# A change to a kernel

A Trainium2 kernel in raw Bass. Each change is traced through the code before it is run; then its result is given, and at the end why.

## The inputs

From the reference program:

~~~python
D_MODEL = 1024
BATCH = 1
SEQ = 512
DEPTH = 2
HEAD_DIM = 64
N_HEADS = D_MODEL // HEAD_DIM
HEADS_PER_MIXER = N_HEADS // 4
GROUP_W = HEADS_PER_MIXER * HEAD_DIM
D_MIX = 4 * GROUP_W
D_FF = 2816
Q_BLOCK = 128
ROPE_THETA = 10000.0
LN_EPS = 1e-5
NORM_EPS = 1e-6
NEG = -1e30
DIFF_QK_DIM = HEAD_DIM // 2
GDN_CONV = 4
GDN_CHUNK = 64
CMP_BLOCK = 32
CMP_STRIDE = 16
CMP_HIDDEN = 256
SLC_BLOCK = 64
SLC_TOPN = 16
WINDOW = 512
FORCE = 1e4
PROJ_SIZES = ((HEADS_PER_MIXER * DIFF_QK_DIM,) * 4 + (GROUP_W,)
              + (GROUP_W,) * 4 + (HEADS_PER_MIXER,) * 2
              + (GROUP_W,) + (HEAD_DIM,) * 6 + (3 * HEADS_PER_MIXER,)
              + (GROUP_W,) * 3)
P_TOTAL = sum(PROJ_SIZES)
kernel_name = 'hybrid_parallel_head_groups_block'
~~~

The reference program's inputs, by name, type and shape:

~~~text
x: float32 [1, 512, 1024]
w_in: float32 [2, 1024, 3220]
w_out: float32 [2, 1024, 1024]
ffn1_w_gu: float32 [2, 1024, 5632]
ffn1_w_down: float32 [2, 2816, 1024]
ffn2_w_gu: float32 [2, 1024, 5632]
ffn2_w_down: float32 [2, 2816, 1024]
ln1_g: float32 [2, 1024]
ln1_b: float32 [2, 1024]
ln2_g: float32 [2, 1024]
ln2_b: float32 [2, 1024]
ln3_g: float32 [2, 1024]
ln3_b: float32 [2, 1024]
diff_lam_q1: float32 [2, 32]
diff_lam_k1: float32 [2, 32]
diff_lam_q2: float32 [2, 32]
diff_lam_k2: float32 [2, 32]
diff_subln_g: float32 [2, 64]
gdn_conv_w: float32 [2, 4, 768]
gdn_a_log: float32 [2, 4]
gdn_dt_bias: float32 [2, 4]
gdn_norm_g: float32 [2, 64]
nsa_pe_k: float32 [2, 32, 64]
nsa_pe_v: float32 [2, 32, 64]
nsa_cmp_k_w1: float32 [2, 2048, 256]
nsa_cmp_k_w2: float32 [2, 256, 64]
nsa_cmp_v_w1: float32 [2, 2048, 256]
nsa_cmp_v_w2: float32 [2, 256, 64]
~~~

## The kernel

This version passes the check below. Parts that the changes do not touch are left out, as marked.

~~~python
import math
from contextlib import ExitStack
import numpy as np
import concourse.bass as bass
from concourse import mybir
F32 = mybir.dt.float32
F32R = mybir.dt.float32r
BF16 = mybir.dt.bfloat16
ALU = mybir.AluOpType
ACT = mybir.ActivationFunctionType
AX = mybir.AxisListType
P = 128
SEQ, DM, DEPTH, DFF = 512, 1024, 2, 2816
T = SEQ // P
KD = DM // P
FC = DFF // P
H, HD, DQK = 4, 64, 32
CH = 64
NCMP = 31
# ... lines 20 to 22 left out
C_GQ, C_GZ, C_GA, C_GB, C_NQ = 768, 1536, 1792, 1796, 1800
C_NKC, C_NVC, C_NVS, C_NVW, C_GATE = 2056, 2120, 2248, 2376, 2440
C_SQ, C_SK, C_SV, C_END = 2452, 2708, 2964, 3220
GDN_W = 3 * H * HD
HW = C_END - GDN_W
# ... lines 28 to 30 left out
PROJ_COLS = [768, 1152, C_GZ, C_GZ + 422, C_GZ + 844, C_GZ + 1264, C_END]
PROJ_LOADS = list(zip(PROJ_COLS, PROJ_COLS[1:])) + [(0, 384), (384, 768)]
RING = 2
SLOT = KD * 2 * GU_W
FFN_LOADS = GU_LOADS + len(DOWN_LOADS)
MIX_LOADS = len(PROJ_LOADS) + 4
# ... lines 37 to 45 left out
FIRST_LOAD = (0, FFN_LOADS, FFN_LOADS + MIX_LOADS)
# ... lines 47 to 50 left out
LEVELS = 6
PARAM_ROWS = 24 + 16 + 16
# ... lines 53 to 58 stand in the diff
        return [(u, "q"), (u, "k"), (u, "kh")]
    h, e = divmod(n - NSA_STEPS, 2 * T)
# ... lines 61 to 69 left out
def attends_after(n):
    s = turned_after(n)
    if s is not None and STEPS[s][1] == T - 1 and STEPS[s][0] % 2:
        return STEPS[s][0] // 2
# ... lines 74 to 84 stand in the diff
        if n < len(STEPS):
# ... lines 86 to 91 stand in the diff
        g = attends_after(n)
        if g is not None:
# ... lines 94 to 136 left out
    at, n = {}, 0
    for name, w in widths:
        at[name] = (n, n + w)
# ... lines 140 to 142 left out
def constants():
    at, n = const_columns()
# ... lines 145 to 157 left out
    blk = np.arange(32)[None, None, :]
# ... lines 159 to 161 left out
    def rope(dim, scale):
        inv = (np.float32(10000.0) ** (-np.arange(0, dim, 2, dtype=np.float32) / dim)).astype(np.float32)
        ang = tok.astype(np.float32) * inv[None, None, :]
        cos, sin = np.cos(ang) * scale, np.sin(ang) * scale
        return cos, np.stack([-sin, sin], 2)
    for pre, dim in (("", HD), ("d", DQK)):
        for kind, scale in (("q", np.float32(dim ** -0.5)), ("k", np.float32(1))):
            cos, sin = rope(dim, scale)
# ... lines 170 to 183 left out
    def __init__(self, sem, per_layer, start=0):
        self.sem, self.per_layer, self.start = sem, per_layer, start
    def at(self, layer, n):
        return self.sem, layer * self.per_layer + (n + self.start)
def trunk_program(nc, a, out):
    items = mixer_items()
    number = {key: n for n, (key, _) in enumerate(items)}
    drainer = {key: who for key, who in items}
    rank, seen = {}, {"act": 0, "dve": 0}
    for key, who in items:
# ... lines 194 to 196 left out
    with ctx:
# ... lines 198 to 202 left out
        def sb(name, shape, dt=F32):
# ... lines 204 to 208 left out
        def sem(name, per_layer, start=0):
# ... lines 210 to 217 left out
        scratch = place("scratch", xT_at, [2 * KD * SEQ], F32)
# ... lines 219 to 222 left out
        w2 = sb("w2", [P, 2, 2, HD])
        stage = sb("stage", [P, P])
        parT = sb("parT", [P, PARAM_ROWS])
# ... lines 226 to 232 left out
        def const(name):
            return consts[:, cat[name][0]:cat[name][1]]
# ... lines 235 to 237 left out
        ident, identb = const("ident"), mask("ident")
# ... lines 239 to 245 left out
        cmx = cols(16)
        gate = cols(T * 12)
# ... lines 248 to 270 left out
        outT = area("mix", off["gmix"], 4 * SEQ).rearrange("p (s t) -> p s t", s=4)
        area("nsaT", off["mix"], 6 * SEQ)
        h_tok = area("h", off["nsaT"], T * HW).rearrange("p (t c) -> p t c", t=T)
        pair0 = off["h"]
        pairT = area("pairT", pair0, 4 * SEQ).rearrange("p (s t) -> p s t", s=4)
        prob = area("prob", off["pairT"], 3 * SEQ).rearrange("p (s t) -> p s t", s=3)
        raw = arena[:, pair0:pair0 + 6 * 515].rearrange("p (j t) -> p j t", j=6)
        conv = area("conv", off["prob"], 6 * SEQ).rearrange("p (j t) -> p j t", j=6)
        siluz = area("siluz", off["conv"], T * 256).rearrange("p (t c) -> p t c", t=T)
# ... lines 280 to 284 left out
        def stacked(u, kind):
            n = {"q": 0, "k": 1, "kh": 2}[kind]
            if u < 2 * H:
                return nsa_r[:, u // 2, :] if n == 0 else nsa_r[:, 3 + n, :] if u % 2 == 0 else win_r[:, n - 1, :]
            if u < UNITS:
                h = (u - 2 * H) // 2
                if n == 2:
                    return (diff0_r, nsa_r[:, 4:6, :], win_r, nsa_r[:, 4:6, :])[h][:, u % 2, :]
                return (pair_r, nsa_r)[h % 2][:, 2 * (u % 2) + n, :]
            return (pair_r, nsa_r)[(u - UNITS) % 2][:, n, :]
        def stack_rows(u, kind):
# ... lines 296 to 309 stand in the diff
        attT = [arena[:, off["mix"] + 3 * SEQ:off["mix"] + 3 * SEQ + 1280], scratch[:, 2560:3840]]
        g0 = off["mix"]
# ... lines 312 to 332 left out
        X = scratch[:, 6144:8192].rearrange("p (t c) -> p t c", t=T)
# ... lines 334 to 343 left out
        proj_used = sem("proj_used", len(PROJ_LOADS))
# ... lines 345 to 347 left out
        bank_filled = sem("bank_filled", len(items))
# ... lines 349 to 357 left out
        drained_act = sem("drained_act", seen["act"])
        conv_silu = sem("conv_silu", 1)
        gates_exp = sem("gates_exp", 1)
        cmp_exp = sem("cmp_exp", 1)
# ... lines 362 to 372 left out
        drained_dve = sem("drained_dve", seen["dve"])
        conv_done = sem("conv_done", 6)
        gates_in = sem("gates_in", 1)
        nsa_rotated = sem("nsa_rotated", 1)
        blocks_ready = sem("blocks_ready", 2)
        cmp_shifted = sem("cmp_shifted", 1)
        cmp_probs = sem("cmp_probs", 1)
# ... lines 380 to 385 left out
        dup_ready = sem("dup_ready", 1)
# ... lines 387 to 392 left out
        waits_taken = sem("waits_taken", 0)
# ... lines 394 to 396 left out
        def filled(layer, key):
            return bank_filled.at(layer, number[key] + 1)
        def drained(layer, key):
            s = drained_act if drainer[key] == "act" else drained_dve
            return s.at(layer, rank[key])
# ... lines 402 to 404 left out
        def slot_at(n):
            return ring[:, n % RING, :]
        def load_arrived(layer, n):
            return slot_loaded[n % RING].at(layer, 32 * (n // RING + 1))
# ... lines 409 to 453 left out
        def _(sp):
# ... lines 455 to 481 left out
            def ffn_loads(l, w):
# ... lines 483 to 493 left out
                for idx, (f0, f1) in enumerate(DOWN_LOADS):
# ... lines 495 to 497 left out
                    src = a["down"][w][l].rearrange("(f p) c -> p f c", p=P)[:, f0:f1, :]
                    sp.dma_start(dst, src).then_inc(slot_loaded[n % RING].sem, 32)
            def mixer_loads(l):
                n = FIRST_LOAD[1]
                for c0, c1 in PROJ_LOADS:
                    wait_slot_free(l, n)
                    dst = ring[:, n % RING, 0:KD * (c1 - c0)].rearrange("p (k c) -> p k c", k=KD)
# ... lines 505 to 528 left out
        def _(pe):
            mm, tr = nc.tensor.matmul, nc.tensor.transpose
# ... lines 531 to 584 left out
            def mixer(l):
                pe.wait_ge(*turned_lo.at(l, 8))
                nxt = [0]
                def fill(*key, narrow=False):
                    q = number[key]
                    assert q == nxt[0], (key, items[nxt[0]])
                    nxt[0] += 1
                    if narrow:
                        pe.sem_inc(waits_taken.sem, 1)
                    if q >= 8:
                        pe.wait_ge(*drained(l, items[q - 8][0]))
                    if narrow:
                        pe.sem_inc(waits_taken.sem, 1)
                    return PS[:, q % 8, :]
                def done(ins):
                    ins.then_inc(bank_filled.sem, 1)
# ... lines 601 to 607 stand in the diff
                        pe.wait_ge(*unit_lo.at(l, FIRST_UNIT[1] + 2 * g + kh + 1))
                        hi, lo, _ = unit_views(1, 2 * g + kh)
                        wv = [e.rearrange("p (k c) -> p k c", k=4) for e in (hi, lo)]
                        for i, b in enumerate(banks_):
                            for k in range(4):
# ... lines 613 to 615 left out
                                else:
                                    ins = split_mm(b[:, 0:w], [e[:, s_] for e in x_], [e[:, k, :] for e in wv],
                                                   kh + k == 0, kh * k == 3)
                            if kh:
# ... lines 620 to 629 stand in the diff
                        hi = at + (w if kind != "q" else 0)
                        if kind == "kh":
                            ins = tr(b[0:w, s_], parts[:, i, hi:hi + w].bitcast(F32), ident)
# ... lines 633 to 636 left out
                for s in range(8):
# ... lines 638 to 690 stand in the diff
                        h, br = divmod(u - 2 * H, 2)
# ... lines 692 to 696 left out
                def scores(n):
                    u, i = STEPS[n]
                    w = (i + 1) * P
                    if n >= NSA_STEPS and i == 0:
                        pe.wait_ge(*drained(l, ("tr", u, "k")))
                        pe.sem_inc(waits_taken.sem, 1)
                        pe.wait_ge(*drained(l, ("tr", u, "kh")))
# ... lines 704 to 717 left out
                def attend(g):
# ... lines 719 to 733 left out
                    for i in range(T):
                        for k in range(i + 1):
                            ins = mm(b[:, i * HD:(i + 1) * HD], lhsT=probT[:, h % 2, k, i * P:(i + 1) * P],
                                     rhs=h_tok[:, k, c:c + HD], start=k == 0, stop=k == i)
                    done(ins)
                for n in range(len(STEPS) + 2):
                    if n < len(STEPS):
                        scores(n)
                        for u, kind in turns_after(n):
# ... lines 743 to 748 stand in the diff
                        attend(attends_after(n))
# ... lines 750 to 756 left out
                for m in range(H * T + 2):
                    if m < H * T:
                        h, j = m // T, T - 1 - m % T
                        if m % T == 0:
                            pe.wait_ge(*drained(l, ("tr", UNITS + h, "k")))
                            pe.wait_ge(*drained(l, ("tr", UNITS + h, "kh")))
# ... lines 763 to 828 left out
                for m in range(LEVELS * T + 1):
# ... lines 830 to 839 left out
                    if m - 1 >= T:
                        lev, i = divmod(m - 1, T)
                        t1 = T1[:, (m - 1) % 2, :]
# ... lines 843 to 929 left out
        def _(act):
            f_ = nc.scalar.activation
# ... lines 932 to 983 left out
            def ffn(l, w):
                s = 3 * w
                def gate(f, par):
                    act.wait_ge(*h_ready.at(l, w * FC - 1 + f))
                    act.wait_ge(*gu_ready.at(l, w * FC + 1 + f))
                    f_(sil[:, par, :], PS[:, par, :], ACT.Silu).then_inc(silu_ready.sem, 1)
# ... lines 990 to 1009 left out
            def mixer(l):
                steps[0] = 0
                def link(ins):
                    steps[0] += 1
                    ins.then_inc(act_done.sem, 1)
                    act.wait_ge(*act_done.at(l, steps[0]))
                def bank_of(*key):
                    act.wait_ge(*filled(l, key))
# ... lines 1018 to 1028 stand in the diff
                    ins.then_inc(tok_hi_ready.sem, 1)
                def drain_heads(dst, *key, **kw):
                    b = bank_of(*key)
                    f_(dst, b[0:dst.shape[0], 0:dst.shape[1]], ACT.Copy, **kw).then_inc(drained_act.sem, 1)
                act.wait_ge(*drained(l, ("par",)))
                for g in range(len(PROJ_LOADS)):
# ... lines 1035 to 1040 stand in the diff
                        b = bank_of("proj", m)
                        if g < 2:
                            nc.scalar.copy(raw[:, m, 3:515], b).then_inc(drained_act.sem, 1)
                        else:
                            c0, c1 = PROJ_LOADS[g]
# ... lines 1046 to 1056 stand in the diff
                link(f_(ab_ln, ab_e, ACT.Ln, bias=1.0))
                f_(ea, prm[:, 256:260], ACT.Exp)
                f_(lamexp, lamdot, ACT.Exp)
                cb, cg = C_GB - GDN_W, C_GATE - GDN_W
# ... lines 1061 to 1079 stand in the diff
                        b = bank_of("sc", n)
                        if n > NSA_STEPS and n % 2:
                            act.wait_ge(*probs_scaled.at(l, NSA_STEPS + (n - NSA_STEPS) // 2))
                        act.wait_ge(*row_max.at(l, n + 1))
                        f_(prob[:, n % 3, 0:w], b[:, 0:w], ACT.Exp, bias=nmax[:, n:n + 1],
                           accum_out=rsum[:, n:n + 1]).then_inc(drained_act.sem, 1)
                        if n == T:
                            split_tok_hi(2)
                        if n == NSA_STEPS + 2 * T * (H - 1):
                            split_tok_hi(3)
                        for u, kind in turns_after(n):
# ... lines 1091 to 1096 stand in the diff
                        nc.scalar.copy(probT[:, u % 2 if u < 2 * H else u // 2 % 2, 0:i + 1, i * P:(i + 1) * P],
                                       b[:, 0:(i + 1) * P].rearrange("p (n q) -> p n q", q=P)) \
                            .then_inc(drained_act.sem, 1)
                    g = attends_after(n)
                    if g is not None and g >= H:
                        b = bank_of("pv", g)
                        nc.scalar.copy(dmix[:, :, HD * (g - H):HD * (g - H + 1)],
                                       b[:, 0:256].rearrange("p (t c) -> p t c", t=T)).then_inc(drained_act.sem, 1)
                act.wait_ge(*norm_sum.at(l, 1))
                f_(rstd[:, 0:16], ssq[:, 0:16], ACT.Sqrt, bias=epses[:, 1:2], scale=1.0 / HD).then_inc(norm_std_ready.sem, 1)
                first = [0, 512, 896, 1152]
                act.preload_act_table_set("natural_log_exp_and_others")
                for m in range(H * T + 2):
                    if m < H * T:
# ... lines 1111 to 1118 left out
                        f_(t, t, ACT.Ln, bias=1.0).then_inc(soft_ln.sem, 1)
                        if m % T == 2 and h + 1 < H:
                            drain_heads(stacked(UNITS + h + 1, "q"), "tr", UNITS + h + 1, "q", scale=HD ** -0.5)
                            drain_heads(stacked(UNITS + h + 1, "kh")[0:HD, :], "tr", UNITS + h + 1, "kh")
                    if m >= 2:
# ... lines 1124 to 1126 left out
                        f_(attT[h % 2][:, first[j]:first[j] + w], b[:, 0:w], ACT.Exp).then_inc(drained_act.sem, 1)
                        if j == 0:
                            b = bank_of("sbo", h)
                            r = slice(HD * (h % 2), HD * (h % 2) + HD)
                            nc.scalar.copy(outT[r, 2 + h // 2, :], b[r, :]).then_inc(drained_act.sem, 1)
                for i in range(T):
                    b = bank_of("gtok", i, 0)
                    nc.scalar.copy(qtok[:, i, :], b[:, 0:256])
                    nc.scalar.copy(ktok[:, i, 0:128], b[:, 256:384]).then_inc(drained_act.sem, 1)
# ... lines 1136 to 1187 left out
        def _(dve):
            v = nc.vector
            tt, ts, stt = v.tensor_tensor, v.tensor_scalar, v.scalar_tensor_tensor
# ... lines 1191 to 1199 left out
            def link(l, ins):
                steps[0] += 1
                ins.then_inc(dve_done.sem, 1)
                dve.wait_ge(*dve_done.at(l, steps[0]))
# ... lines 1204 to 1268 left out
            def mixer(l):
                def bank_of(*key):
                    dve.wait_ge(*filled(l, key))
                    return bank(key)
                def drain(ins):
                    ins.then_inc(drained_dve.sem, 1)
                def tiles(x_):
                    return x_.rearrange("p (t c) -> p t c", t=T)
                def over(col, n):
                    return col.unsqueeze(2).broadcast_to([col.shape[0], col.shape[1], n])
                def head_scale(dst, src, colmn):
                    for i in range(T):
                        c = over(colmn[:, i * H:(i + 1) * H], HD)
                        ins = tt(dst[:, i, :].rearrange("p (h d) -> p h d", h=H),
                                 src[:, i, :].rearrange("p (h d) -> p h d", h=H), c, ALU.mult)
                    return ins
                b = bank_of("par")
# ... lines 1286 to 1292 stand in the diff
                    for m in proj_items(g):
                        if m % 2 == 0:
                            continue
                        b = bank_of("proj", m)
                        if g < 2:
                            drain(v.tensor_copy(raw[:, m, 3:515], b))
                        else:
                            c0, c1 = PROJ_LOADS[g]
                            d = c0 - (GDN_W if c0 >= C_GZ else 0)
                            drain(v.tensor_copy(h_tok[:, (m - 6) % 4, d:d + c1 - c0], b[:, 0:c1 - c0]))
                    for j in ([], [0, 1], [2, 3], [4, 5], [], [], [], [])[g]:
                        dve.wait_ge(*drained(l, ("proj", j)))
                        link(l, ts(conv[:, j, :], raw[:, j, 0:SEQ], parT[:, j:j + 1], None, ALU.mult))
                        for k in range(1, 4):
                            ins = stt(out=conv[:, j, :], in0=raw[:, j, k:k + SEQ], scalar=parT[:, 6 * k + j:6 * k + j + 1],
                                      in1=conv[:, j, :], op0=ALU.mult, op1=ALU.add)
# ... lines 1309 to 1314 stand in the diff
                link(l, tt(tiles(ab_x), h_tok[:, :, ca:ca + H],
                           prm[:, 260:264].unsqueeze(1).broadcast_to([P, T, H]), ALU.add))
                link(l, stt(out=ab_abs, in0=ab_x, scalar=-1.0, in1=ab_x, op0=ALU.mult, op1=ALU.max))
                lam = rinv[:, 0:1]
# ... lines 1319 to 1345 stand in the diff
                        ins = tt(lo, x_, hi.bitcast(F32), ALU.subtract)
# ... lines 1347 to 1353 stand in the diff
                dve.wait_ge(*gates_exp.at(l, 1))
                for s in (beta, gate):
                    link(l, ts(s, s, 1.0, None, ALU.add))
                    link(l, v.reciprocal(s, s))
                link(l, stt(out=ab_ln, in0=ab_x, scalar=0.0, in1=ab_ln, op0=ALU.max, op1=ALU.add))
                link(l, stt(out=tiles(gdec), in0=tiles(ab_ln), scalar=-1.0,
# ... lines 1360 to 1404 stand in the diff
                        return
                    p_ = prob[:, n % 3, 0:(i + 1) * P]
                    dve.wait_ge(*drained(l, ("sc", n)))
                    if n < NSA_STEPS:
                        g = gates[:, i, u // 2, 1 + u % 2:2 + u % 2]
                        link(l, v.reciprocal(rsum[:, n:n + 1], rsum[:, n:n + 1]))
                        ts(p_, p_, rsum[:, n:n + 1], g, ALU.mult, ALU.mult).then_inc(probs_scaled.sem, 1)
# ... lines 1412 to 1414 left out
                    stt(out=p_, in0=prob[:, (n - 1) % 3, 0:(i + 1) * P], scalar=rsum[:, n - 1:n], in1=p_,
                        op0=ALU.mult, op1=ALU.add).then_inc(probs_scaled.sem, 1)
                for n in range(len(STEPS) + 2):
                    if n < len(STEPS):
# ... lines 1419 to 1423 left out
                        if n == NSA_STEPS + 2 * T * (H - 1):
                            split_tok_lo(3)
# ... lines 1426 to 1431 stand in the diff
                        u, i = STEPS[n - 2]
                        b = bank_of("tp", n - 2)
                        drain(v.tensor_copy(probT[:, u % 2, 0:i + 1, i * P:(i + 1) * P],
                                            b[:, 0:(i + 1) * P].rearrange("p (n q) -> p n q", q=P)))
                    g = attends_after(n)
# ... lines 1437 to 1442 stand in the diff
                        ins = tt(tmp[:, i, :], src[:, i, :], src[:, i, :], ALU.mult)
                    link(l, ins)
# ... lines 1445 to 1464 left out
                for m in range(H * T):
# ... lines 1466 to 1469 left out
                    drain(stt(out=soft[:, h % 2, first[j]:first[j] + w], in0=b[:, 0:w], scalar=0.0,
# ... lines 1471 to 1473 left out
                    tt(d, d, const("sb01"), ALU.mult).then_inc(soft_ready.sem, 1)
                    if m % T == 2 and h + 1 < H:
                        drain_copy(stacked(UNITS + h + 1, "k"), "tr", UNITS + h + 1, "k")
# ... lines 1477 to 1481 left out
                drain(v.tensor_copy(gcol[0:64, 32:64], b[0:64, 32:64]))
# ... lines 1483 to 1522 left out
                for n in range(2 * T):
                    i, p = divmod(n, 2)
                    rows = slice(p * CH, (p + 1) * CH)
# ... lines 1526 to 1579 left out
            def link(l, ins):
                steps[0] += 1
                ins.then_inc(pool_done.sem, 1)
                pool.wait_ge(*pool_done.at(l, steps[0]))
# ... lines 1584 to 1669 left out
~~~

## The check

Each version is built for the chip and then run in the instruction-level simulator with its race detector on. The run must end, and the outputs must be finite and agree with the reference within bounds. A version can fail by a data race, a semaphore race, a deadlock, NaN or inf, wrong values, a read of memory that it has not written, or a refusal by the build. The simulator fills memory that was never written with NaN and refuses most reads of bytes that still belong to an earlier tile.

## Change 1, to the kernel above

~~~diff
--- before.py
+++ after.py
@@ -53,6 +53,8 @@
 NSA_STEPS = 2 * H * T
 STEPS = [(u, i) for u in range(2 * H) for i in range(T)] + \
         [(2 * H + 2 * h + br, i) for h in range(H) for i in range(T) for br in range(2)]
+COMPRESSED = {0: [("kcmp",), ("vcmp",)], 2: [("cs",)], 6: [("cpT", 0), ("cpT", 1)], 7: [("co", 0)],
+              8: [("cpT", 2), ("cpT", 3), ("co", 1)]}
 def turns_after(n):
     if n in (NSA_STEPS - 3, NSA_STEPS - 2):
         u = 2 * H + n - (NSA_STEPS - 3)
@@ -74,11 +76,11 @@
     return None
 def mixer_items():
     q = [(("par",), "dve")]
-    q += [(("proj", m), ("act", "dve")[m % 2]) for m in range(30)]
-    q += [(("trn", s), ("act", "dve")[s % 2]) for s in range(8)]
+    q += [(("proj", m), ("act", "dve")[m % 2]) for m in range(26)]
     q += [(("dup", s), "act") for s in range(2)]
-    q += [(("hid", s), "act") for s in range(2)] + [(("kcmp",), "dve"), (("vcmp",), "dve"), (("cs",), "dve")]
-    q += [(("cpT", h), ("act", "dve")[h % 2]) for h in range(H)] + [(("co", j), "dve") for j in range(2)]
+    q += [(("proj", m), ("act", "dve")[m % 2]) for m in range(26, 30)]
+    q += [(("hid", s), "act") for s in range(2)]
+    q += [(("trn", s), ("act", "dve")[s % 2]) for s in range(8)] + [(("hidT",), "act")]
     def turn(u, kind):
         q.append((("tr", u, kind), {"q": "act", "k": "dve", "kh": "act"}[kind]))
     for n in range(len(STEPS) + 2):
@@ -86,6 +88,7 @@
             q.append((("sc", n), "act"))
             for u, kind in turns_after(n):
                 turn(u, kind)
+            q += [(key, "act" if key in (("cpT", 0), ("cpT", 2)) else "dve") for key in COMPRESSED.get(n, [])]
         if turned_after(n) is not None:
             s = n - 2
             q.append((("tp", s), "dve" if s < NSA_STEPS and STEPS[s][1] == 2 else "act"))
@@ -296,14 +299,15 @@
             w = DQK if 2 * H <= u < UNITS else HD
             return w if kind == "kh" else 2 * w
         parts = place("parts", xT_at + 4096, [T, 1024], F32R)
-        dupT = scratch[:, 0:1024].rearrange("p (s t) -> p s t", s=2)
-        blk = scratch[:, 1024:1024 + 992].rearrange("p (s j c) -> p s j c", s=2, j=16)
-        cpTs = scratch[:, 2048:4096].rearrange("p (t c) -> p t c", t=T)
-        csb = prob[:, 0, :].rearrange("p (n c) -> p n c", c=32)
+        dup = pairT[:, 0:2, :].rearrange("p s (t c) -> p s t c", c=P)
+        dupT = prob[:, 0:2, :]
+        blk = siluz.rearrange("p t c -> p (t c)")[:, 0:992].rearrange("p (s j c) -> p s j c", s=2, j=16)
+        hid_tok = pairT[:, 2, :].rearrange("p (s c) -> p s c", s=2)
         hid = pairT[:, 3, 0:128].rearrange("p (s f c) -> p s f c", s=2, f=2)
         kcmpT = pairT[:, 3, 128:160]
         vcmp = pairT[:, 3, 160:224]
-        dup = pairT[:, 0:2, :].rearrange("p s (t c) -> p s t c", c=P)
+        csb = pairT[:, 2, :].rearrange("p (n c) -> p n c", c=32)
+        cpTs = pairT[:, 0:2, :]
         probT = scratch[:, 0:4096].rearrange("p (b k q) -> p b k q", b=2, k=T)
         tmpl = scratch[:, 2816:2816 + 1024].rearrange("p (t c) -> p t c", t=T)
         soft = scratch[:, 0:2560].rearrange("p (b n) -> p b n", b=2)
@@ -601,7 +605,16 @@
                 pe.wait_ge(*params_loaded.at(l, 16 * PARAM_DMAS))
                 b = fill("par", narrow=True)
                 done(tr(b[:, 0:PARAM_ROWS], stage[0:PARAM_ROWS, :], ident[0:PARAM_ROWS, 0:PARAM_ROWS]))
+                def turn_heads(b, src, width):
+                    for i in range(T):
+                        ins = tr(b[0:width, i * P:(i + 1) * P], src(i), ident)
+                    return ins
                 for g in range(len(PROJ_LOADS)):
+                    if g == len(PROJ_LOADS) - 1:
+                        pe.wait_ge(*dup_ready.at(l, 1))
+                        for s in range(2):
+                            b = fill("dup", s)
+                            done(turn_heads(b, lambda i: dup[:, s, i, :], P))
                     w = PROJ_LOADS[g][1] - PROJ_LOADS[g][0]
                     banks_ = [fill("proj", m) for m in proj_items(g)]
                     for kh in range(2):
@@ -620,10 +633,15 @@
                                 done(ins)
                         if not kh:
                             ins.then_inc(proj_used.sem, 1)
-                def turn_heads(b, src, width):
-                    for i in range(T):
-                        ins = tr(b[0:width, i * P:(i + 1) * P], src(i), ident)
-                    return ins
+                for s in range(2):
+                    n = FIRST_LOAD[1] + len(PROJ_LOADS) + s
+                    pe.wait_ge(*load_arrived(l, n))
+                    pe.wait_ge(*blocks_ready.at(l, s + 1))
+                    b = fill("hid", s, narrow=True)
+                    wv = slot_at(n).rearrange("p (k c) -> p k c", k=16)
+                    for k in range(16):
+                        ins = mm(b[0:NCMP, 0:256], lhsT=blk[:, s, k, :], rhs=wv[:, k, :], start=k == 0, stop=k == 15)
+                    done(ins)
                 def turn_parts(b, at, w, kind):
                     for i in range(T):
                         s_ = slice(i * P, (i + 1) * P)
@@ -638,53 +656,47 @@
                     b = fill("trn", s, narrow=True)
                     done(turn_parts(b, 2 * HD * s if s < 4 else 512 + 2 * HD * ((s - 4) // 2), HD,
                                     "q" if s < 4 else ("k", "kh")[s % 2]))
-                pe.wait_ge(*dup_ready.at(l, 1))
+                pe.wait_ge(*drained(l, ("hid", 1)))
+                b = fill("hidT", narrow=True)
                 for s in range(2):
-                    b = fill("dup", s)
-                    done(turn_heads(b, lambda i: dup[:, s, i, :], P))
-                for s in range(2):
-                    n = FIRST_LOAD[1] + len(PROJ_LOADS) + s
-                    pe.wait_ge(*load_arrived(l, n))
-                    pe.wait_ge(*blocks_ready.at(l, s + 1))
-                    b = fill("hid", s)
-                    wv = slot_at(n).rearrange("p (k c) -> p k c", k=16)
                     for f in range(2):
-                        for k in range(16):
-                            ins = mm(b[:, f * 32:f * 32 + NCMP], lhsT=wv[:, k, f * P:(f + 1) * P],
-                                     rhs=blk[:, s, k, :], start=k == 0, stop=k == 15)
-                    done(ins)
-                pe.wait_ge(*drained(l, ("hid", 1)))
-                b = fill("kcmp", narrow=True)
-                for f in range(2):
-                    for e in range(2):
-                        ins = mm(b[HD * e:HD * e + HD, 0:NCMP], lhsT=w2[:, 0, f, :], rhs=hid[:, 0, f, 0:NCMP],
-                                 start=f == 0, stop=f == 1)
+                        c = (2 * s + f) * 32
+                        ins = tr(b[:, c:c + NCMP], hid_tok[0:NCMP, s, f * P:(f + 1) * P], ident[0:NCMP, 0:NCMP])
                 done(ins)
-                b = fill("vcmp", narrow=True)
-                for f in range(2):
-                    ins = mm(b[0:NCMP, 0:HD], lhsT=hid[:, 1, f, 0:NCMP], rhs=w2[:, 1, f, :], start=f == 0, stop=f == 1)
-                done(ins)
-                pe.wait_ge(*drained(l, ("kcmp",)))
-                b = fill("cs")
-                for i in range(T):
-                    for h in range(H):
-                        c = (i * H + h) * 32
-                        ins = mm(b[:, c:c + NCMP], lhsT=stacked(2 * h, "q")[:, i * P:(i + 1) * P].bitcast(F32),
-                                 rhs=kcmpT[:, 0:NCMP], start=True, stop=True)
-                done(ins)
-                pe.wait_ge(*cmp_probs.at(l, 1))
-                for h in range(H):
-                    b = fill("cpT", h, narrow=True)
-                    for i in range(T):
-                        ins = tr(b[0:NCMP, i * P:(i + 1) * P], csb[:, i * H + h, 0:NCMP], ident)
-                    done(ins)
-                for j in range(2):
-                    pe.wait_ge(*drained(l, ("cpT", 2 * j)))
-                    pe.wait_ge(*drained(l, ("cpT", 2 * j + 1)))
-                    b = fill("co", j, narrow=True)
-                    for e in range(2):
-                        ins = mm(b[HD * e:HD * (e + 1), :], lhsT=vcmp[0:NCMP, :], rhs=cpTs[0:NCMP, 2 * j + e, :],
-                                 start=True, stop=True)
+                def compressed(name, j=0):
+                    if name == "kcmp":
+                        pe.wait_ge(*drained(l, ("hidT",)))
+                        b = fill("kcmp", narrow=True)
+                        for f in range(2):
+                            for e in range(2):
+                                ins = mm(b[HD * e:HD * e + HD, 0:NCMP], lhsT=w2[:, 0, f, :],
+                                         rhs=hid[:, 0, f, 0:NCMP], start=f == 0, stop=f == 1)
+                    elif name == "vcmp":
+                        b = fill("vcmp", narrow=True)
+                        for f in range(2):
+                            ins = mm(b[0:NCMP, 0:HD], lhsT=hid[:, 1, f, 0:NCMP], rhs=w2[:, 1, f, :],
+                                     start=f == 0, stop=f == 1)
+                    elif name == "cs":
+                        pe.wait_ge(*drained(l, ("kcmp",)))
+                        b = fill("cs", narrow=True)
+                        for n in range(T * H):
+                            i, h = divmod(n, H)
+                            ins = mm(b[:, n * 32:n * 32 + NCMP],
+                                     lhsT=stacked(2 * h, "q")[:, i * P:(i + 1) * P].bitcast(F32),
+                                     rhs=kcmpT[:, 0:NCMP], start=True, stop=True)
+                    elif name == "cpT":
+                        pe.wait_ge(*cmp_probs.at(l, 1))
+                        b = fill("cpT", j, narrow=True)
+                        for i in range(T):
+                            ins = tr(b[0:NCMP, i * P:(i + 1) * P], csb[:, i * H + j, 0:NCMP], ident)
+                    else:
+                        pe.wait_ge(*drained(l, ("cpT", 2 * j)))
+                        pe.sem_inc(waits_taken.sem, 1)
+                        pe.wait_ge(*drained(l, ("cpT", 2 * j + 1)))
+                        b = fill("co", j, narrow=True)
+                        for e in range(2):
+                            ins = mm(b[HD * e:HD * (e + 1), :], lhsT=vcmp[0:NCMP, :], rhs=cpTs[0:NCMP, e, :],
+                                     start=True, stop=True)
                     done(ins)
                 def turn(u, kind):
                     if u < UNITS:
@@ -743,6 +755,8 @@
                             if kind == "q" and (u == 2 * H or u == UNITS):
                                 pe.wait_ge(*tok_lo_ready.at(l, 2 if u < UNITS else 3))
                             turn(u, kind)
+                        for key in COMPRESSED.get(n, []):
+                            compressed(*key)
                     if turned_after(n) is not None:
                         turn_probs(n - 2)
                     if attends_after(n) is not None:
@@ -1018,11 +1032,11 @@
                     return bank(key)
                 def split_tok_hi(n):
                     if n == 1:
-                        act.wait_ge(*nsa_rotated.at(l, 1))
+                        act.wait_ge(*filled(l, ("proj", 29)))
                     elif n == 2:
                         act.wait_ge(*diff_rotated.at(l, 1))
                         act.wait_ge(*filled(l, ("trn", 7)))
-                    else:
+                    elif n == 3:
                         act.wait_ge(*filled(l, ("tr", UNITS - 1, "k")))
                     for hi, _, x_ in token_parts(n):
                         ins = nc.scalar.copy(hi, x_)
@@ -1035,6 +1049,13 @@
                     if g + 1 < len(PROJ_LOADS):
                         split_hi(l, 1, 2 * g + 2)
                         split_hi(l, 1, 2 * g + 3)
+                    if g == 5:
+                        act.wait_ge(*conv_done.at(l, 6))
+                        f_(conv[:, :, :], conv[:, :, :], ACT.Silu).then_inc(conv_silu.sem, 1)
+                    if g == 7:
+                        act.wait_ge(*nsa_rotated.at(l, 1))
+                        for s in range(2):
+                            drain_heads(dupT[:, s, :], "dup", s)
                     for m in proj_items(g):
                         if m % 2:
                             continue
@@ -1046,11 +1067,18 @@
                             d = c0 - (GDN_W if c0 >= C_GZ else 0)
                             nc.scalar.copy(h_tok[:, (m - 6) % 4, d:d + c1 - c0], b[:, 0:c1 - c0]) \
                                 .then_inc(drained_act.sem, 1)
-                act.wait_ge(*conv_done.at(l, 6))
-                f_(conv[:, :, :], conv[:, :, :], ACT.Silu).then_inc(conv_silu.sem, 1)
+                split_tok_hi(1)
+                for s in range(2):
+                    b = bank_of("hid", s)
+                    f_(hid_tok[0:NCMP, s, :], b[0:NCMP, 0:256], ACT.Silu).then_inc(drained_act.sem, 1)
                 act.wait_ge(*gates_in.at(l, 1))
                 z = C_GZ - GDN_W
                 link(f_(siluz[:, :, :], h_tok[:, :, z:z + 256], ACT.Silu))
+                for s in range(0, 8, 2):
+                    drain_heads(stacked(2 * s, "q") if s < 4 else stacked(s // 2 - 2, "k"), "trn", s)
+                b = bank_of("hidT")
+                nc.scalar.copy(hid[:, :, :, 0:NCMP], b[:, 0:128].rearrange("p (s f c) -> p s f c", s=2, f=2)[:, :, :, 0:NCMP]) \
+                    .then_inc(drained_act.sem, 1)
                 act.sem_inc(waits_taken.sem, 1)
                 act.preload_act_table_set("natural_log_exp_and_others")
                 link(f_(ab_e, ab_abs, ACT.Exp, scale=-1.0))
@@ -1061,19 +1089,6 @@
                 f_(beta.rearrange("p (t h) -> p t h", t=T), h_tok[:, :, cb:cb + H], ACT.Exp, scale=-1.0)
                 f_(gate.rearrange("p (t h) -> p t h", t=T), h_tok[:, :, cg:cg + 12], ACT.Exp,
                    scale=-1.0).then_inc(gates_exp.sem, 1)
-                split_tok_hi(1)
-                for s in range(0, 8, 2):
-                    drain_heads(stacked(2 * s, "q") if s < 4 else stacked(s // 2 - 2, "k"), "trn", s)
-                for s in range(2):
-                    drain_heads(dupT[:, s, :], "dup", s)
-                for s in range(2):
-                    b = bank_of("hid", s)
-                    f_(hid[:, s, :, 0:NCMP], b[:, 0:64].rearrange("p (f c) -> p f c", f=2)[:, :, 0:NCMP],
-                       ACT.Silu).then_inc(drained_act.sem, 1)
-                act.wait_ge(*cmp_shifted.at(l, 1))
-                f_(csb[:, :, 0:NCMP], csb[:, :, 0:NCMP], ACT.Exp).then_inc(cmp_exp.sem, 1)
-                for h in (0, 2):
-                    drain_heads(cpTs[0:NCMP, h, :], "cpT", h)
                 for n in range(len(STEPS) + 2):
                     if n < len(STEPS):
                         w = (STEPS[n][1] + 1) * P
@@ -1091,6 +1106,12 @@
                             if kind != "k":
                                 drain_heads(stacked(u, kind)[0:stack_rows(u, kind), :], "tr", u, kind,
                                             **(dict(scale=HD ** -0.5) if u == UNITS and kind == "q" else {}))
+                        if n == 3:
+                            act.wait_ge(*cmp_shifted.at(l, 1))
+                            f_(csb[:, :, 0:NCMP], csb[:, :, 0:NCMP], ACT.Exp).then_inc(cmp_exp.sem, 1)
+                        for key in COMPRESSED.get(n, []):
+                            if drainer[key] == "act":
+                                drain_heads(cpTs[0:NCMP, 0, :], *key)
                     if turned_after(n) is not None and drainer[("tp", n - 2)] == "act":
                         u, i = STEPS[n - 2]
                         b = bank_of("tp", n - 2)
@@ -1286,7 +1307,36 @@
                 v.memset(raw[:, :, 0:3], 0.0)
                 drain(v.tensor_copy(parT[:, :], b[:, 0:PARAM_ROWS]))
                 dve.wait_ge(*drained(l, ("par",)))
+                def rotate(part, n, c):
+                    for i in range(T):
+                        src = h_tok[:, i, c:c + (256 if part == "q" else 384)].rearrange("p (n w) -> p n w", n=n)
+                        src = src[:, :, 0:HD].rearrange("p n (a d) -> p n a d", a=2)
+                        cos = const("c" + part)[:, i * 32:(i + 1) * 32].unsqueeze(1).unsqueeze(1)
+                        sin = const("s" + part)[:, i * 64:(i + 1) * 64].rearrange("p (a d) -> p a d", a=2).unsqueeze(1)
+                        t0 = prob[:, 0, 0:64 * n].rearrange("p (n a d) -> p n a d", n=n, a=2)
+                        t1 = prob[:, 1, 0:64 * n].rearrange("p (n a d) -> p n a d", n=n, a=2)
+                        tt(t0, src, cos.broadcast_to([P, n, 2, 32]), ALU.mult)
+                        link(l, tt(t1, src[:, :, ::-1, :], sin.broadcast_to([P, n, 2, 32]), ALU.mult))
+                        ins = tt(src, t0, t1, ALU.add)
+                        if part == "q" and i == T - 1:
+                            ins.then_inc(nsa_rotated.sem, 1)
+                        else:
+                            link(l, ins)
+                def compression_blocks():
+                    for s in range(2):
+                        dve.wait_ge(*drained(l, ("dup", s)))
+                        for r in range(2):
+                            rows = slice(HD * r, HD * (r + 1))
+                            src = dupT[rows, s, :].rearrange("p (c q) -> p q c", q=16)
+                            for e in range(2):
+                                pe_ = over(parT[rows, 24 + 16 * s + 8 * e:24 + 16 * s + 8 * e + 8], NCMP)
+                                ins = tt(blk[rows, s, 8 * e:8 * e + 8, :], src[:, r::2, e:e + NCMP], pe_, ALU.add)
+                                if r == 0 or e == 0:
+                                    link(l, ins)
+                        ins.then_inc(blocks_ready.sem, 1)
                 for g in range(len(PROJ_LOADS)):
+                    if g == 7:
+                        compression_blocks()
                     if g + 1 < len(PROJ_LOADS):
                         split_lo(l, 1, 2 * g + 2)
                         split_lo(l, 1, 2 * g + 3)
@@ -1309,6 +1359,15 @@
                             if k < 3:
                                 link(l, ins)
                         ins.then_inc(conv_done.sem, 1)
+                    if g == 5:
+                        dve.wait_ge(*drained(l, ("proj", 16)))
+                        dve.wait_ge(*drained(l, ("proj", 17)))
+                        rotate("k", 3, C_NKC - GDN_W)
+                        for s, c in ((0, C_NKC - GDN_W), (1, C_NVC - GDN_W)):
+                            ins = v.tensor_copy(dup[:, s].rearrange("p t (a d) -> p t a d", a=2),
+                                                h_tok[:, :, c:c + HD].unsqueeze(2).broadcast_to([P, T, 2, HD]))
+                        ins.then_inc(dup_ready.sem, 1)
+                        rotate("q", 4, C_NQ - GDN_W)
                 dve.wait_ge(*drained(l, ("proj", 28)))
                 dve.wait_ge(*drained(l, ("proj", 29)))
                 ca = C_GA - GDN_W
@@ -1319,27 +1378,6 @@
                 prod = prob[:, 2, 0:64]
                 link(l, tt(prod, prm[:, 0:64], prm[:, 64:128], ALU.mult))
                 v.tensor_reduce(lamdot, prod.rearrange("p (a d) -> p a d", a=2), AX.X, ALU.add).then_inc(gates_in.sem, 1)
-                for i in range(T):
-                    cq, ck = C_NQ - GDN_W, C_NKC - GDN_W
-                    for src, kind, n in ((h_tok[:, i, cq:cq + 256].rearrange("p (n a d) -> p n a d", n=4, a=2), "q", 4),
-                                         (h_tok[:, i, ck:ck + 384].rearrange("p (n w) -> p n w", n=3)[:, :, 0:HD]
-                                          .rearrange("p n (a d) -> p n a d", a=2), "k", 3)):
-                        cos = const("c" + kind)[:, i * 32:(i + 1) * 32].unsqueeze(1).unsqueeze(1)
-                        sin = const("s" + kind)[:, i * 64:(i + 1) * 64].rearrange("p (a d) -> p a d", a=2).unsqueeze(1)
-                        t0 = prob[:, 0, 0:64 * n].rearrange("p (n a d) -> p n a d", n=n, a=2)
-                        t1 = prob[:, 1, 0:64 * n].rearrange("p (n a d) -> p n a d", n=n, a=2)
-                        tt(t0, src, cos.broadcast_to([P, n, 2, 32]), ALU.mult)
-                        link(l, tt(t1, src[:, :, ::-1, :], sin.broadcast_to([P, n, 2, 32]), ALU.mult))
-                        ins = tt(src, t0, t1, ALU.add)
-                        if i == T - 1 and kind == "k":
-                            ins.then_inc(nsa_rotated.sem, 1)
-                        else:
-                            link(l, ins)
-                dve.wait_ge(*nsa_rotated.at(l, 1))
-                for s, c in ((0, C_NKC - GDN_W), (1, C_NVC - GDN_W)):
-                    ins = v.tensor_copy(dup[:, s].rearrange("p t (a d) -> p t a d", a=2),
-                                        h_tok[:, :, c:c + HD].unsqueeze(2).broadcast_to([P, T, 2, HD]))
-                ins.then_inc(dup_ready.sem, 1)
                 def split_tok_lo(n):
                     dve.wait_ge(*tok_hi_ready.at(l, n))
                     for hi, lo, x_ in token_parts(n):
@@ -1347,7 +1385,7 @@
                     ins.then_inc(tok_lo_ready.sem, 1)
                 def drain_copy(dst, *key):
                     b = bank_of(*key)
-                    drain(v.tensor_copy(dst, b[0:dst.shape[0], :]))
+                    drain(v.tensor_copy(dst, b[0:dst.shape[0], 0:dst.shape[1]]))
                 split_tok_lo(1)
                 for s in range(1, 8, 2):
                     drain_copy(stacked(2 * s, "q") if s < 4 else stacked(s // 2 - 2, "kh")[0:HD, :], "trn", s)
@@ -1360,45 +1398,37 @@
                             in1=ea.unsqueeze(1).broadcast_to([P, T, H]), op0=ALU.mult, op1=ALU.mult))
                 link(l, tt(lam, lamexp[:, 1:2], lamexp[:, 0:1], ALU.subtract))
                 tt(neglam, lam, prm[:, 264:265], ALU.subtract).then_inc(gates_ready.sem, 1)
-                for s in range(2):
-                    dve.wait_ge(*drained(l, ("dup", s)))
-                    for r in range(2):
-                        rows = slice(HD * r, HD * (r + 1))
-                        src = dupT[rows, s, :].rearrange("p (c q) -> p q c", q=16)
-                        for e in range(2):
-                            pe_ = over(parT[rows, 24 + 16 * s + 8 * e:24 + 16 * s + 8 * e + 8], NCMP)
-                            ins = tt(blk[rows, s, 8 * e:8 * e + 8, :], src[:, r::2, e:e + NCMP], pe_, ALU.add)
-                            if r == 0 or e == 0:
-                                link(l, ins)
-                    ins.then_inc(blocks_ready.sem, 1)
-                b = bank_of("kcmp")
-                drain(v.tensor_copy(kcmpT[:, 0:NCMP], b[:, 0:NCMP]))
-                b = bank_of("vcmp")
-                drain(v.tensor_copy(vcmp[0:NCMP, :], b[0:NCMP, 0:HD]))
-                b = bank_of("cs")
+                gates = tiles(gate).rearrange("p t (h b) -> p t h b", b=3)
                 cn = csb[:, :, 0:NCMP]
                 def by_tile(x_):
                     return x_.rearrange("p (t h) c -> p t h c", t=T)
                 def tile_mask(name):
                     return tiles(const(name)).unsqueeze(2).broadcast_to([P, T, H, 32])[:, :, :, 0:NCMP]
-                drain(tt(by_tile(cn), by_tile(b.rearrange("p (n c) -> p n c", c=32)[:, :, 0:NCMP]),
-                         tile_mask("cneg"), ALU.add))
-                dve.wait_ge(*drained(l, ("cs",)))
-                link(l, v.tensor_reduce(cmx, cn, AX.X, ALU.max))
-                tt(cn, cn, over(cmx, NCMP), ALU.subtract).then_inc(cmp_shifted.sem, 1)
-                dve.wait_ge(*cmp_exp.at(l, 1))
-                link(l, v.tensor_reduce(cmx, cn, AX.X, ALU.add))
-                link(l, v.reciprocal(cmx, cmx))
-                link(l, tt(cn, cn, over(cmx, NCMP), ALU.mult))
-                link(l, tt(by_tile(cn), by_tile(cn), tile_mask("c01"), ALU.mult))
-                gates = tiles(gate).rearrange("p t (h b) -> p t h b", b=3)
-                tt(by_tile(cn), by_tile(cn), gates[:, :, :, 0].unsqueeze(3).broadcast_to([P, T, H, NCMP]),
-                   ALU.mult).then_inc(cmp_probs.sem, 1)
-                for h in (1, 3):
-                    drain_copy(cpTs[0:NCMP, h, :], "cpT", h)
-                for j in range(2):
-                    drain_copy(outT[:, j, :], "co", j)
-                dve.wait_ge(*drained(l, ("co", 1)))
+                def compressed(name, j=0):
+                    if name == "kcmp":
+                        drain_copy(kcmpT[:, 0:NCMP], "kcmp")
+                    elif name == "vcmp":
+                        drain_copy(vcmp[0:NCMP, :], "vcmp")
+                    elif name == "cs":
+                        b = bank_of("cs")
+                        drain(tt(by_tile(cn), by_tile(b.rearrange("p (n c) -> p n c", c=32)[:, :, 0:NCMP]),
+                                 tile_mask("cneg"), ALU.add))
+                        dve.wait_ge(*drained(l, ("cs",)))
+                        link(l, v.tensor_reduce(cmx, cn, AX.X, ALU.max))
+                        tt(cn, cn, over(cmx, NCMP), ALU.subtract).then_inc(cmp_shifted.sem, 1)
+                    elif name == "cpT":
+                        if drainer[("cpT", j)] == "dve":
+                            drain_copy(cpTs[0:NCMP, 1, :], "cpT", j)
+                    else:
+                        drain_copy(outT[:, j, :], "co", j)
+                def compressed_probs():
+                    dve.wait_ge(*cmp_exp.at(l, 1))
+                    link(l, v.tensor_reduce(cmx, cn, AX.X, ALU.add))
+                    link(l, v.reciprocal(cmx, cmx))
+                    link(l, tt(cn, cn, over(cmx, NCMP), ALU.mult))
+                    link(l, tt(by_tile(cn), by_tile(cn), tile_mask("c01"), ALU.mult))
+                    tt(by_tile(cn), by_tile(cn), gates[:, :, :, 0].unsqueeze(3).broadcast_to([P, T, H, NCMP]),
+                       ALU.mult).then_inc(cmp_probs.sem, 1)
                 def scale_probs(n):
                     u, i = STEPS[n]
                     if n >= NSA_STEPS and u % 2 == 0:
@@ -1426,6 +1456,10 @@
                         for u, kind in turns_after(n):
                             if kind == "k":
                                 drain_copy(stacked(u, kind)[0:stack_rows(u, kind), :], "tr", u, kind)
+                        if n == 4:
+                            compressed_probs()
+                        for key in COMPRESSED.get(n, []):
+                            compressed(*key)
                     if 1 <= n <= len(STEPS):
                         scale_probs(n - 1)
                     if turned_after(n) is not None and drainer[("tp", n - 2)] == "dve":
@@ -1437,6 +1471,8 @@
                     if g is not None and g < H:
                         b = bank_of("pv", g)
                         r = slice(HD * (g % 2), HD * (g % 2) + HD)
+                        if g == 0:
+                            dve.wait_ge(*drained(l, ("co", 1)))
                         drain(tt(outT[r, g // 2, :], outT[r, g // 2, :], b[r, :], ALU.add))
                 def sums_of_squares(dst, src, tmp, last):
                     for i in range(T):
~~~

### Trace

1. Hunks in order.
 - `COMPRESSED` table: keys 0, 2, 6, 7, 8.
 - `mixer_items`: `dup` before proj 26, then `hid`, `trn`, new `hidT`; the compressed keys are spread over the score steps.
 - Views: `dup` and `cpTs` in pairT[0:2], `dupT` in prob[0:2], `blk` in siluz, `hid_tok` and `csb` in pairT[2].
 - PE: `dup` at the last projection load, `hid` with operands swapped, `hidT` transposes, `compressed`, called after the turns.
 - ACT: changed `split_tok_hi` wait, conv Silu at g=5, dup drains at g=7, hid into `hid_tok`, later siluz, exp of `csb` at n=3, cpT drains.
 - DVE: `rotate` and `dup` at g=5, `compression_blocks` at g=7, `drain_copy` bounded in width, `compressed`, `compressed_probs` at n=4, a wait on co 1 at pv 0.

2. Do fills follow the items? PROJ_LOADS has 6+2=8 entries. Loads 0 and 1 hold three banks each (raw m 0..5), the other six hold four: 30 items, so g=7 is proj 26..29. PE fills `dup` when `g == len(PROJ_LOADS) - 1`, before them. Numbers: par 0, proj 0..25 at 1..26, dup 27, 28, proj 26..29 at 29..32, hid 33, 34, trn 35..42, hidT 43. Then sc0 44, kcmp 45, vcmp 46, sc1 47, sc2 48, cs 49, tp0 50, sc3 51, tp1 52, sc4 53, tp2 54, sc5 55, tp3 56, sc6 57, cpT0 58, cpT1 59, tp4 60, sc7 61, co0 62, tp5 63, sc8 64, cpT2 65, cpT3 66, co1 67, tp6 68, sc9 69, tp7 70, pv0 71. PE's loop runs scores, turns, `compressed`, `turn_probs`, attend: the same order.

3. Do drains follow rank? ACT: dup 0, 1 before proj 26 at g=7; hid; even trn; hidT; then sc, turns, cpT 0 or 2, tp. DVE: odd trn, kcmp and vcmp at n=0, cs at 2, cpT1 at 6, co0 at 7, cpT3 then co1 at 8, each before tp. Both agree with the list.

4. Is rotation at g=5 early for its data? NQ is 1800..2056 and the K/V group 2056..2440, in loads 1536..1958, 1958..2380 and 2380..2800, that is m 6..17. `drained(l, ("proj", 16))` and 17 cover both engines, since each count is monotone. Later projection drains write other h_tok columns. Shapes are the old ones: n=4 of 64, n=3 of 128 cut to HD.

5. Does rotation tread on `raw`? raw spans 6*515=3090 columns from pair0, so pairT (2048) and prob's first 1042. Its last readers are the conv chains at g=3 on DVE itself. ACT's raw writes were waited through `drained(l, ("proj", j))`. ACT's later writes to pairT and prob follow `conv_done.at(l, 6)` at its g=5. Clear on every side.

6. `dup` and `dupT`. The k rotation links its last add, then the copies raise dup_ready, and PE waits for it. ACT writes `dupT` over the rotation's t0 and t1: does it wait? `act.wait_ge(*nsa_rotated.at(l, 1))`, raised by the last q add, which is the last reader. DVE reads dupT after `drained(l, ("dup", s))`. ACT next writes prob at sc0 after row_max, raised by DVE after those reads.

7. Could g=5..7 lock? PE at g=7 waits for dup_ready, which DVE raises at the end of g=5, needing PE's fills only through proj 21. PE's g=6 needs units 12, 13, split at the start of g=5. ACT at g=7 needs nsa_rotated, already on DVE's path; DVE at g=7 needs dup drains from ACT. dup 27, 28 reuse banks of proj 18, 19; proj 26 that of proj 20. There is no cycle.

8. `blk` in siluz: 2*16*31=992 of 1024. All rows and all 16 blocks are written (r twice, e twice). PE waits for blocks_ready. ACT's Silu into siluz comes after `bank_of("hid", s)` for both s, and that increment sits on the last reading matmul, so the overwrite is ordered.

9. `hid` operands: lhsT 128x31, rhs 128x256, output 31x256 fp32, 1 KiB in a bank. `hidT` turns [31,128] four times into columns 0, 32, 64, 96; ACT copies only 31 of each 32, and kcmp and vcmp read only 0:NCMP. No unwritten column is touched. PE waits for `drained(l, ("hid", 1))` before hidT and for hidT before kcmp; vcmp follows kcmp on PE.

10. `split_tok_hi(1)` writes parts, which lie over xT at scratch 4096. The old wait was nsa_rotated; it is now `filled(l, ("proj", 29))`, so every projection matmul has finished reading xT. The rotated h_tok was waited for by ACT at g=7. Both needs are met.

11. `cs` reads four q heads from trn0..3. Only kcmp is named, so are trn drains ordered? Fill 48 waits for item 40 (trn5, dve) and fill 49 for item 41 (trn6, act); both counts cover trn0..3. `csb` overwrites hid_tok, which hidT read; DVE waits for filled cs, later in the same count.

12. Loop by hand. n=2: DVE takes cs, raises cmp_shifted. n=3: ACT's sc3 needs row_max 4, which DVE gives at n=3, then exp raises cmp_exp. n=4: DVE's `compressed_probs` waits for it; ACT does not need DVE's n=4 work first. n=6: cpT0 and cpT1 wait for cmp_probs. n=8: cpT2 goes into cpTs[0] after filled cpT2, behind co0 in PE's count, so co0's reads are over. co1 waits for cpT2 (ACT, after sc8, whose row_max DVE gives first) and cpT3 (DVE). The bank waits 65→57, 66→58, 67→59, 68→60, 71→63 all name earlier steps. No cycle.

13. Later owners: pairT is refilled by turns at steps 29, 30, after co1 at 8; their filled counts order the overwrite. outT: co0 and co1 are drained at 7 and 8; pv0 at n=9 (s=7, unit 1) waits for `drained(l, ("co", 1))` first.

14. Removed waits: the self-wait on nsa_rotated in DVE is replaced by the link on the last k add before `dup`. The co 1 wait moved to pv 0. csb left prob, so scores write prob freely.

15. Quadrants and engines: compression operands share `rows`; the new copies start at partition 0; PSUM is read by ACT and DVE only. Pool's body, the consumers of conv_silu and `wait_slot_free` are left out, so an earlier conv_silu cannot be followed there.

16. Nothing found fails. The riskiest new access is ACT's dupT drain over rotation scratch while projections run, closed by `act.wait_ge(*nsa_rotated.at(l, 1))`; next is siluz over blk, closed by `bank_of("hid", s)`. The forecast is a pass, with the unseen Pool code as the remaining doubt.

Verdict before the run: it passes the check (chance of passing: 79 in 100).

### Result

The version failed with a data race.

~~~text
RaceCondition: Single-core race (core 0)
WRITE(nsa_r_76) without proper synchronization with prior op READ(nsa_r_76) which is PE instruction #2446, but this WRITE is only synchronized with PE instructions through #2429.
Prior Instruction I-2290 :  PE Matmult wait:S[drained_dve]>=R[PE_tmp_2287] out=[dt.float32@banks_set+2048:[[4096, 128], [1, 128]]] in=[dt.float32r@nsa_r_76_set+2048:[[3072, 128], [1, 128]], dt.float32r@nsa_r_76_set:[[3072, 128], [1, 128]]] start_tensor_calc=True stop_tensor_calc=False tile_size=(128, 128) tile_position=(0, 0) 
Current Instruction I-6673 : ACT Activation wait:S[bank_filled]>=R[Activation_tmp_6670] out=[dt.float32r@nsa_r_76_set+2048:[[3072, 128], [1, 512]]] in=[dt.float32@banks_set+3584:[[4096, 128], [1, 512]], 0, 1, 0] func=ActivationFunctionType.Copy  update:S[drained_act]++1
~~~

## Trying a fix

Offsets count elements. The PE read covers `nsa_r` slots 4 and 0 and writes bank 4: `sc` 0, item 44. The ACT write is slot 4 from bank 7: `trn` 4, item 39, unit 0's "k". Its bank wait covers PE through trn 4's last transpose, #2429; twelve transposes for trn 5..7 and four for `hidT` put sc 0's first matmul at #2446. The change moved `trn` next to the scores. Fill 43 waits for item 35 and fill 44 for item 36, so neither covers item 39, nor item 40, trn 5 on DVE, unit 0's "kh". Step 11 checked only `cs`. PE must wait for both drains before sc 0; `scores` already does so for later units. Unit 1's slots, items 41 and 42, are covered by fills 49 and 50, before sc 4.

~~~diff
--- before.py
+++ after.py
@@ -710,4 +710,8 @@
                     u, i = STEPS[n]
                     w = (i + 1) * P
+                    if n == 0:
+                        pe.wait_ge(*drained(l, ("trn", 4)))
+                        pe.sem_inc(waits_taken.sem, 1)
+                        pe.wait_ge(*drained(l, ("trn", 5)))
                     if n >= NSA_STEPS and i == 0:
                         pe.wait_ge(*drained(l, ("tr", u, "k")))
~~~

The two waits order sc 0 after the drains of both key slots. No lock arises: the trn banks are filled earlier, ACT drains trn 4 before it waits for `hidT`, and DVE drains trn 5 before `gates_exp`. No item or count changes, and the `sem_inc` between the waits copies the form used for later units. The doubt is a second fault in the moved areas, above all where Pool's left-out code touches them. Chance of passing: 77 in 100.

The patched version passed the check.

The pass confirms that the race went with the two waits, which order sc 0 behind the drains it reads, so the patch cures the fault. The patched version was not run on a chip. That trn 5 also needs a wait, and that trn 6 has four transposes, rests on left-out lines; no run tested either wait alone. Sc 0 must follow the drains of what it reads; `kcmp` and `vcmp`, later in PE's order, now also come after trn 5's drain, which they do not read. The printed code shows no other place to mend.

## Why change 1 failed

The deciding rule is from the code: sc 0 must wait for the drains it reads. Before the change, `pe.wait_ge(*drained(l, ("hid", 1)))` gave that cover for ACT's drains and `pe.wait_ge(*drained(l, ("kcmp",)))` for DVE's, by count alone. The bank waits gave it as well: sc 0 was item 52 and trn 4 and trn 5 were items 35 and 36, for which fills 43 and 44 waited. After the change sc 0 is item 44, only five behind trn 4 and four behind trn 5, so no bank wait up to sc 0 reaches either. The Trainium skill's architecture overview has engines synchronize only through semaphores, so a chip can read stale keys too (not run).

The trace in hindsight. Step 11 asked the right question of the wrong reader: "`cs` reads four q heads from trn0..3 ... are trn drains ordered?" The first readers of trn drains in the step loop are sc0 and sc1, whose operands no step checked. Step 12 lists bank waits from 65 on and leaves out 44→36.

Step 14's list of removed waits is also incomplete. In the passing kernel ACT drained trn, then dup, then hid, so PE's wait for hid 1 implied trn 6; the kcmp wait, before `cs`, implied trn 7. Step 3 recorded ACT's new order, with hid ahead of even trn, without noticing that the hid wait, quoted in step 9, had lost that meaning. The kcmp wait for `cs` moved to n = 2, after sc0 to sc2.

Step 16's finding that nothing fails is therefore false. The patched version puts the missing order back at n = 0.

To carry over. When a change reorders drains on a shared counting semaphore, delays a wait, or brings a reader closer to the drains it reads in the item list, list what each old wait, bank waits included, covered by count alone, and recheck the first reader of each buffer, including the first trip of the loop that follows.
